# A change to a kernel

A Trainium2 kernel in raw Bass. Each change is traced through the code before it is run; then its result is given, and at the end why.

## The inputs

From the reference program:

~~~python
D_MODEL = 2048
BATCH = 1
SEQ = 256
DEPTH = 2
N_EVEN = (DEPTH + 1) // 2
N_ODD = DEPTH // 2
N_MEM = 256
RMS_EPS = 1e-6
D_FF = 4 * D_MODEL
DN_HEADS = 8
DN_HEAD_DIM = 128
DN_WIDTH = DN_HEADS * DN_HEAD_DIM
DN_CONV = 3
DN_CHUNK = 64
SC_WIDTH = D_MODEL - DN_WIDTH
SC_CONV = 3
EV_IN = 4 * DN_WIDTH + 4 * DN_HEADS + 3 * SC_WIDTH
EV_OUT = DN_WIDTH + SC_WIDTH
DSA_PATTERNS = ((128, 1), (512, 4), (2048, 16))
DSA_GROUPS = len(DSA_PATTERNS)
DSA_HEADS_PER_GROUP = 4
DSA_HEAD_DIM = 128
DSA_HEADS = DSA_GROUPS * DSA_HEADS_PER_GROUP
DSA_QKV = DSA_HEADS * DSA_HEAD_DIM
DSA_OUT = DSA_HEADS_PER_GROUP * DSA_HEAD_DIM
REL_BUCKETS = 32
REL_MAX_DIST = 1024
NEG_INF = -1e30
RW_HEADS = 8
RW_HEAD_DIM = 64
RW_WIDTH = RW_HEADS * RW_HEAD_DIM
RW_DECAY_LORA = 64
RW_AAA_LORA = 64
RW_GATE_LORA = 128
RW_SPLITS = (RW_WIDTH, RW_WIDTH, RW_WIDTH, RW_DECAY_LORA, RW_DECAY_LORA, RW_AAA_LORA, RW_AAA_LORA, RW_GATE_LORA)
RW_IN = sum(RW_SPLITS)
RW_GN_EPS = 64e-5
XA_HEADS = 4
~~~

The reference program's inputs, by name, type and shape:

~~~text
x: float32 [1, 256, 2048]
mem: float32 [1, 256, 2048]
rel_bias: float32 [32, 12]
norm_mix: float32 [2, 2048]
norm_xattn: float32 [2, 2048]
norm_mem: float32 [2, 2048]
norm_ffn: float32 [2, 2048]
xa_wq: float32 [2, 2048, 512]
xa_wk: float32 [2, 2048, 512]
xa_wv: float32 [2, 2048, 512]
xa_wo: float32 [2, 512, 2048]
xa_qn: float32 [2, 128]
xa_kn: float32 [2, 128]
ffn_w1: float32 [2, 2048, 8192]
ffn_w2: float32 [2, 8192, 2048]
ev_w_in: float32 [1, 2048, 7200]
ev_w_out: float32 [1, 2048, 2048]
dn_conv: float32 [1, 3072, 3]
dn_a_log: float32 [1, 2, 8]
dn_dt_bias: float32 [1, 2, 8]
dn_norm: float32 [1, 128]
sc_conv: float32 [1, 1024, 3]
od_w_in: float32 [1, 2048, 6528]
od_w_out: float32 [1, 1024, 2048]
ca_qn: float32 [1, 128]
ca_kn: float32 [1, 128]
rw_mu: float32 [1, 1920]
rw_w0: float32 [1, 2, 512]
rw_w2: float32 [1, 2, 64, 512]
rw_a0: float32 [1, 2, 512]
rw_a2: float32 [1, 2, 64, 512]
rw_g2: float32 [1, 128, 512]
rw_k_k: float32 [1, 512]
rw_k_a: float32 [1, 512]
rw_r_k: float32 [1, 8, 64]
rw_ln_w: float32 [1, 512]
rw_ln_b: float32 [1, 512]
~~~

## The kernel

This version passes the check below. Parts that the changes do not touch are left out, as marked.

~~~python
from contextlib import ExitStack
import concourse.bass as bass
from concourse import mybir
P = 128
D = 2048
S = 256
NT = S // P
KD = D // P
RAW = 4
SPLIT = 4
AHEAD = SPLIT
UNIT = 1024
# ... lines 13 to 21 left out
MULT, ADD, SUB, MAX = ALU.mult, ALU.add, ALU.subtract, ALU.max
DN_H = 8
DN_W = DN_H * P
DSA_G = 3
DSA_HG = 4
DSA_H = DSA_G * DSA_HG
# ... lines 28 to 32 left out
RW_H = 8
RW_N = 64
RW_W = RW_H * RW_N
RW_F = RW_W // P
# ... lines 37 to 52 left out
    at, chunk, unit = {}, 0, 0
    for name, chunks, units in GEMMS:
        at[name] = (chunk, unit)
# ... lines 56 to 58 left out
CONST_COLS = [
# ... lines 60 to 63 left out
PARAM_COLS = [
# ... lines 65 to 72 left out
    at, n = {}, 0
    for name, width in table:
        at[name] = slice(n, n + width)
# ... lines 76 to 79 left out
        self.engine, self.sem, self.n = engine, sem, 0
# ... lines 81 to 84 left out
def build(nc, x_in, mem_in, stream, small, wide, masks, bias_table, rel_bias, bias_line, bias_rows, x_out):
    starts, n_chunks, n_units = gemm_starts()
    C, n_const = columns(CONST_COLS)
    Q, n_param = columns(PARAM_COLS)
    WD, n_wide = columns(WIDE_COLS)
    ctx = ExitStack()
    with ctx:
        def sem(name):
            return ctx.enter_context(nc.semaphore(name))
        at = [1152]
# ... lines 95 to 103 left out
        const = place("const", [P, n_const])
        par = place("par", [P, n_param])
# ... lines 106 to 130 left out
        bank = [ctx.enter_context(nc.psum_tensor(f"bank{i}", [P, 512], F32)) for i in range(8)]
        aux = bank[4:]
# ... lines 133 to 142 left out
        def W(at, *shape):
            return view(work, at, *shape)
        def H(at, *shape):
            return view(hwork, at, *shape)
        def R(at, *shape):
            return view(rwork, at, *shape)
        def M(at, *shape):
            return view(mwork, at, *shape)
# ... lines 151 to 154 left out
        ident = const[:, C["ident"]]
# ... lines 156 to 193 left out
        s_bt_in, s_bias_m, s_bias_s, s_bias_out = (sem(n) for n in ("s_bt_in", "s_bias_m", "s_bias_s", "s_bias_out"))
        s_bias_in = [sem("s_bias_in0"), sem("s_bias_in1")]
        s_bias_line = sem("s_bias_line")
        s_pool_set = sem("s_pool_set")
        s_oss, s_oms0, s_osd0 = (sem(n) for n in ("s_oss", "s_oms0", "s_osd0"))
        s_ok, s_okt, s_okT_a, s_okT_d = (
            sem(n) for n in ("s_ok", "s_okt", "s_okT_a", "s_okT_d"))
        s_ol, s_onm, s_oexp, s_op, s_opt, s_optT, s_opv, s_oyc = (
            sem(n) for n in ("s_ol", "s_onm", "s_oexp", "s_op", "s_opt", "s_optT", "s_opv", "s_oyc"))
        s_tables, s_rw, s_rtanh, s_rwm, s_rlw0, s_lw, s_rgm, s_rgs, s_ram, s_ra, s_rvt, s_rv = (
            sem(n) for n in ("s_tables", "s_rw", "s_rtanh", "s_rwm", "s_rlw0", "s_lw", "s_rgm", "s_rgs", "s_ram", "s_ra", "s_rvt", "s_rv"))
        s_kk0, s_kksq, s_kkm, s_kkms, s_kksd, s_kk, s_kd, s_pr, s_prm, s_bon = (
            sem(n) for n in ("s_kk0", "s_kksq", "s_kkm", "s_kkms", "s_kksd", "s_kk", "s_kd", "s_pr", "s_prm", "s_bon"))
# ... lines 207 to 219 left out
        def wait_chunks_taken(eng, chunk):
            for parity in range(2):
                n = (chunk + 1 - parity) // 2
                if n:
                    eng.wait_ge(s_taken[parity], 2 * n)
# ... lines 225 to 236 left out
        def pe_keep_busy(out, n):
            for _ in range(n):
                nc.tensor.matmul(out[:, 0:256], lhsT=ident, rhs=const[:, 0:256], start=True, stop=True)
# ... lines 240 to 253 left out
        def hi_upto(act, n):
            while next_hi[0] < min(n, n_units):
                write_hi(act, next_hi[0])
                next_hi[0] += 1
        def lo_upto(dve, n):
            while next_lo[0] < min(n, n_units):
                write_lo(dve, next_lo[0])
                next_lo[0] += 1
        class Gemm:
# ... lines 263 to 308 left out
            def column_chunk(self, c, tiles=4, k_ready=None, after_unit=None):
                acc = self.banks(c)
                for i in range(tiles):
                    for j in range(2):
                        n = c * self.per + 2 * i + j
                        w_hi, w_lo = self.unit(n)
                        used = 1
                        if (i, j) == (tiles - 1, 1) and tiles < 4:
                            used += 2 * (4 - tiles)
                            self.unit(n + used - 1)
                        for kk in range(8):
                            k = 8 * j + kk
                            if k_ready and i == 0:
                                k_ready(k)
                            cols = slice(kk * P, (kk + 1) * P)
                            out = acc[i // 2][:, (i % 2) * S:(i % 2 + 1) * S]
                            nc.tensor.matmul(out, lhsT=w_hi[:, cols], rhs=hT_hi[:, k, :], start=k == 0, stop=False)
                            nc.tensor.matmul(out, lhsT=w_hi[:, cols], rhs=hT_lo[:, k, :], start=False, stop=False)
                            m = nc.tensor.matmul(out, lhsT=w_lo[:, cols], rhs=hT_hi[:, k, :], start=False, stop=k == KD - 1)
                        m.then_inc(s_used, used)
                        if after_unit:
                            after_unit(2 * i + j)
        def wide_bank(g, i):
            return bank[2 * (g % 2) + 4 * (i // 2) + i % 2]
        def chunk_done(name, c):
            return starts[name][1] + UNITS_OF[name] * (c + 1)
        def chunk_banks(name, c):
            parity = (starts[name][0] + c) % 2
            return bank[2 * parity:2 * parity + 2], s_taken[parity]
# ... lines 338 to 360 left out
        def pe_norm(pe, name, before=()):
# ... lines 362 to 465 left out
        def pe_hT(pe, name, tiles=KD):
# ... lines 467 to 612 left out
        def pt_out(b):
            t, hp = b // 2, b % 2
            dst = xpT[:, :, 2 * hp:2 * hp + 2, t * P:(t + 1) * P].rearrange("p m i s -> p i m s")
            return dst, aux[b][:, :].rearrange("p (i m s) -> p i m s", i=2, s=P)
        def act_out_cross(act, l, out_name):
# ... lines 618 to 659 left out
            for n, b in enumerate(XB):
                t, hp = b // 2, b % 2
                act.wait_ge(s_xnm, 4 * l + n + 1)
                for i in range(2):
                    j = t * XA_H + 2 * hp + i
                    nc.scalar.activation(xp[:, t, 2 * hp + i, :], aux[b][:, i * S:(i + 1) * S], ACT.Exp,
                                         bias=xa_nm[:, j:j + 1], scale=xa_rq[:, j:j + 1],
                                         accum_out=xa_sum[:, j:j + 1]).then_inc(s_xexp, 1)
# ... lines 668 to 674 left out
            for n, b in enumerate(XB):
# ... lines 676 to 678 left out
                dst, src = pt_out(b)
# ... lines 680 to 695 left out
        def dve_out_cross(dve, l, out_name):
            start = {n: starts[n][1] for n in (out_name, f"mem_k{l}", f"xa_q{l}", f"mem_v{l}")}
            for c in range(4):
                if c == 3 and l == 0:
                    lo_upto(dve, chunk_done(out_name, c) + AHEAD)
                    dve.wait_ge(s_mm, 3)
                    nc.vector.tensor_scalar(mm_ms, mm_ss, 1.0 / D, RMS_EPS, MULT, ADD).then_inc(s_mm, 1)
# ... lines 703 to 756 left out
            for n, b in enumerate(XB):
# ... lines 758 to 760 left out
                dst, src = pt_out(b)
                nc.vector.tensor_copy(dst, src).then_inc(s_xpt_d, 1)
# ... lines 763 to 774 left out
        def dve_add_to_x(dve, name, c):
# ... lines 776 to 778 left out
            for t in range(NT):
                cols = x[:, t, c * 512:(c + 1) * 512]
                nc.vector.tensor_tensor(cols, cols, banks[t][:, :], ADD).then_inc(taken, 1)
# ... lines 782 to 801 left out
        def act_ffn(act, l):
            name = f"ffn{l}"
            hi_upto(act, starts[name][1] + AHEAD)
            def one_turn(turn, last):
                for c in range(FF_CHUNKS):
# ... lines 807 to 812 left out
                    for i in range(4):
                        nc.scalar.activation(relu[:, c % 2, i * S:(i + 1) * S], wide_bank(g, i)[:, S:2 * S],
                                             ACT.Copy).then_inc(s_um, 1)
# ... lines 816 to 819 left out
                    nc.scalar.activation(u_hi[:, 4 * c:4 * c + 4, :].rearrange("p k s -> p (k s)"), relu[:, c % 2],
                                         ACT.Square).then_inc(s_uh, 1)
# ... lines 822 to 828 left out
        def dve_ffn(dve, l):
            name = f"ffn{l}"
            lo_upto(dve, starts[name][1] + AHEAD)
            def one_turn(turn, last):
                for c in range(FF_CHUNKS):
# ... lines 834 to 848 left out
                    for t in range(NT):
                        cols = x[:, t, (c - 4) * 512:(c - 3) * 512]
                        nc.vector.scalar_tensor_tensor(out=cols, in0=banks[t][:, :], scalar=linv[:, t:t + 1], in1=cols,
                                                       op0=MULT, op1=ADD).then_inc(taken, 1)
# ... lines 853 to 932 left out
        def act_inv(act, group, views, between):
            _, Tt, Pm, _, Tf = views
            for level in range(1, LEVELS):
                for d in range(2):
# ... lines 937 to 940 left out
                    nc.scalar.activation(Pm[rows, d], aux[d][rows, 0:4 * HALF].rearrange("p (m n) -> p m n", n=HALF),
                                         ACT.Copy).then_inc(iv_ps, 1)
# ... lines 943 to 1008 left out
        def stat(at, n=32):
# ... lines 1010 to 1018 left out
        FIRST = (0, 1)
# ... lines 1020 to 1026 left out
        def act_rows_hi(act):
            act.wait_ge(s_head_pe, 2)
            nc.scalar.activation(rowsT.rearrange("p d s -> p (d s)"), aux[2][:, :], ACT.Copy).then_inc(s_head_act, 1)
        def dve_rows_lo(dve):
            dst = rowsT.rearrange("p d s -> p (d s)")[32:64]
            dve.wait_ge(s_head_act, 3)
            nc.vector.tensor_tensor(dst, aux[2][32:64, :], f32(dst), SUB).then_inc(s_head_dve, 1)
# ... lines 1034 to 1133 left out
        def pe_delta_pre(pe, hp, d, piece):
# ... lines 1135 to 1143 left out
            if hp == 1 and piece == "kk":
                wait_chunks_taken(pe, after("ev_sc"))
# ... lines 1146 to 1210 left out
        def take_turned(act, dst, first):
            act.wait_ge(s_kvt, first + 4)
            for b in range(4):
                out = dst.rearrange("p t (h e) -> p t h e", e=P)[:, :, 2 * b:2 * b + 2, :]
                nc.scalar.activation(out, aux[b][:, :].rearrange("p (t h e) -> p t h e", t=NT, e=P),
                                     ACT.Copy).then_inc(s_kv_a, 1)
        def act_even(act):
            nc.scalar.activation(ab_hi[:, :], par[:, Q["ab_w"]], ACT.Copy).then_inc(s_abw, 1)
            nc.scalar.activation(eye_r[:, :], ident, ACT.Copy)
            nc.scalar.activation(neg_r.rearrange("p d n -> p (d n)"), const[:, C["neg"]], ACT.Copy)
            nc.scalar.activation(pick[:, :], const[:, C["pick"]], ACT.Copy).then_inc(s_head_act, 1)
            def gates():
# ... lines 1223 to 1227 left out
                nc.scalar.activation(soft, soft, ACT.Ln, bias=1.0).then_inc(s_sp, 1)
            def silu(c):
                act.wait_ge(s_cv, c + 1)
                dst = (dn_qT, dn_kT, dn_vT)[c // 2][:, 4 * (c % 2):4 * (c % 2) + 4, :]
                nc.scalar.activation(dst, conv[c % 2], ACT.Silu).then_inc(s_silu, 1)
            for c in range(6):
# ... lines 1234 to 1240 left out
                for b in range(2):
                    nc.scalar.activation(stage[c % 2][:, 2 * b:2 * b + 2, 1:S + 1],
                                         banks[b][:, :].rearrange("p (h s) -> p h s", s=S), ACT.Copy).then_inc(taken, 1)
# ... lines 1244 to 1255 left out
            def take_cgate(c):
# ... lines 1257 to 1260 left out
                for b in range(2):
                    nc.scalar.activation(cgate[:, 2 * b:2 * b + 2, :], banks[b][:, :].rearrange("p (h s) -> p h s", s=S),
                                         ACT.Copy).then_inc(taken, 1)
            def square_turned(act):
                for b in range(4):
                    act.wait_ge(s_kvt, 9 + b)
                    for t in range(NT):
                        for i in range(2):
                            h = 2 * b + i
                            m = nc.scalar.activation(q_sq[:, t, h], aux[b][:, (2 * t + i) * P:(2 * t + i + 1) * P], ACT.Square,
                                                     accum_out=dn_ms[:, t, h:h + 1])
# ... lines 1272 to 1279 left out
            nc.scalar.activation(ecum, cum, ACT.Exp).then_inc(s_head_act, 1)
# ... lines 1281 to 1283 left out
            nc.scalar.activation(dn_sd, dn_ms, ACT.Sqrt).then_inc(s_head_act, 1)
# ... lines 1285 to 1307 left out
            for b in range(4):
                nc.scalar.activation(hT_hi[:, SC_TILE[b]:SC_TILE[b] + 2, :], yscT[:, 2 * b:2 * b + 2, :], ACT.Copy).then_inc(s_ysp, 1)
            act.wait_ge(s_oms, 1)
            nc.scalar.activation(o_sd, o_ms, ACT.Sqrt).then_inc(s_osd, 1)
            hi_upto(act, starts["ev_out"][1] + AHEAD + 2)
            act.wait_ge(s_o, 4)
            for b in range(4):
                act.wait_ge(s_yt, b + 1)
                nc.scalar.activation(hT_hi[:, DN_TILE[b]:DN_TILE[b] + 2, :], aux[b][:, :].rearrange("p (h s) -> p h s", s=S),
                                     ACT.Copy).then_inc(s_ysp, 1)
            act_out_cross(act, 0, "ev_out")
        def act_delta_pre(act, hp, d):
# ... lines 1320 to 1322 left out
            for m, t, j in each_of(hp, d):
                i_ = nc.scalar.activation(Dm[:, d, m], pre_banks(hp, d)["mask"][:, m * P:(m + 1) * P], ACT.Exp,
                                          bias=ncum[:, t, j:j + 1])
# ... lines 1326 to 1328 left out
            src = pre_banks(hp, d)["cum"][:, :].rearrange("p (i t s) -> p i t s", t=NT, s=P)[:, :, 1 - FIRST[d], :]
            nc.scalar.activation(eg[:, d], src, ACT.Exp).then_inc(s_eg, 1)
# ... lines 1331 to 1333 left out
        def act_delta_tail(act, hp, steps):
            for step in steps:
                ready, src, dst, done = ((s_vn1, 0, vn1, s_vn1s), (s_S, 1, S1, s_Ss), (s_vn2, 1, vn2, s_vn2s))[step]
                act.wait_ge(ready, hp + 1)
                nc.scalar.activation(dst.rearrange("p d i e -> p (d i) e"), four(bank[src]), ACT.Copy).then_inc(done, 1)
# ... lines 1339 to 1353 left out
        def dve_even(dve):
# ... lines 1355 to 1359 left out
            nc.vector.tensor_tensor(ab_lo[:, :], par[:, Q["ab_w"]], f32(ab_hi[:, :]), SUB).then_inc(s_abw, 1)
# ... lines 1361 to 1389 left out
            wait_chunks_taken(dve, after("ev_gate"))
# ... lines 1391 to 1425 left out
            nc.vector.tensor_scalar(dn_ms, dn_ms, 1e-6, None, ADD).then_inc(s_dsq, 1)
# ... lines 1427 to 1476 left out
            nc.vector.tensor_scalar(o_ms, o_ss, 1.0 / P, RMS_EPS, MULT, ADD).then_inc(s_oms, 1)
# ... lines 1478 to 1528 left out
        def pool_delta_values(pool, hp):
            if hp:
                pool.wait_ge(s_o, hp)
            for d in range(2):
                t1, t2 = FIRST[d], 1 - FIRST[d]
                root = slice(8 + 2 * hp, 10 + 2 * hp)
                for dst, src, w in ((vb1, dn_v[:, t1], dn_sd[:, t1, root]), (vb2, dn_v[:, t2], dn_sd[:, t2, root]),
                                    (kd1, dn_k[:, t1], per_dir(kds, t1, d, hp))):
                    v = src[:, 2 * hp * P:(2 * hp + 2) * P].rearrange("p (i e) -> p i e", e=P)
                    m = nc.gpsimd.tensor_tensor(dst[:, d], v, lanes(w, P), MULT)
# ... lines 1539 to 1548 left out
        def pool_even(pool):
            pool_delta_masks(pool, 0)
            for hp in range(DN_GROUPS):
                for level in range(2, MASKS):
                    if hp == 0 and level == 4:
                        wait_chunks_taken(pool, after("ev_sc"))
# ... lines 1555 to 1574 left out
        rel = st[0:NB, 112:112 + DSA_H]
# ... lines 1576 to 1579 left out
            for g in range(DSA_G):
                nc.tensor.matmul(bank[g + 1][0:DSA_HG, :], lhsT=rel[:, g * DSA_HG:(g + 1) * DSA_HG],
                                 rhs=btab[:, g, :], start=True, stop=True).then_inc(s_bias_m, 1)
        def act_bias(act):
            act.dma_start(rel[0:N_BUCKETS], rel_bias).then_inc(s_bt_in, 16)
            act.dma_start(btab, bias_table.rearrange("b (g n) -> b g n", g=DSA_G)).then_inc(s_bt_in, 16)
        def act_bias_out(act):
            for g in range(DSA_G):
                act.wait_ge(s_bias_m, g + 1)
                nc.scalar.activation(brow[:, g, :], bank[g + 1][0:DSA_HG, :], ACT.Copy).then_inc(s_bias_s, 1)
            act.wait_ge(s_bias_s, DSA_G)
            act.dma_start(bias_line.rearrange("(g h) n -> h g n", g=DSA_G), brow).then_inc(s_bias_line, 16)
# ... lines 1592 to 1606 stand in the diff
        def pe_window(pe):
            pe_hT(pe, "mix1")
            q, k, v = (Gemm(pe, n) for n in ("od_q", "od_k", "od_v"))
            def ssq(c):
                taken_of(pe, "od_q", c)
                for t in range(NT):
                    for i in range(4):
                        at = t * DSA_H + 4 * c + i
                        m = nc.tensor.matmul(aux[0][:, at:at + 1], lhsT=oq_sq[:, c % 2, i, t * P:(t + 1) * P],
                                             rhs=ones_col, start=True, stop=True)
                m.then_inc(s_oss, 1)
            q.column_chunk(0)
            q.column_chunk(1)
            ssq(0)
            q.column_chunk(2)
            ssq(1)
            k.row_chunk(0, hT_tile)
            ssq(2)
            k.row_chunk(1, hT_tile)
            k.row_chunk(2, hT_tile)
# ... lines 1627 to 1651 stand in the diff
                for g in range(DSA_G):
                    h = g * DSA_HG + hg
# ... lines 1654 to 1669 stand in the diff
                pe.wait_ge(s_optT, n + 1)
                if n >= 2:
                    pe.wait_ge(s_oyc, n - 1)
                for g in range(DSA_G):
                    for mt in range(NT):
                        h = g * DSA_HG + hg
                        m = nc.tensor.matmul(bank[p][:, 0:P], lhsT=ov[:, mt, h * P:(h + 1) * P],
                                             rhs=oPT[:, p, 2 * g + mt, :], start=g + mt == 0, stop=g + mt == 3)
                m.then_inc(s_opv, 1)
# ... lines 1679 to 1684 stand in the diff
                    pe.wait_ge(s_optT, n)
                for g in range(DSA_G):
                    for mt in range(NT):
                        j = 2 * g + mt
                        m = nc.tensor.transpose(bank[2 + j // 4][:, (j % 4) * P:(j % 4 + 1) * P],
                                                osc[n % 3][:, g, mt * P:(mt + 1) * P], ident)
                m.then_inc(s_opt, 1)
                if n:
                    mix(n - 1)
            mix(len(ITEMS) - 1)
        def act_window(act):
            act.wait_ge(s_gqk, 2)
            for c in range(3):
                banks, taken = chunk_banks("od_q", c)
                hi_upto(act, chunk_done("od_q", c) + AHEAD)
                act.wait_ge(s_used, chunk_done("od_q", c))
                if c == 2:
                    act.wait_ge(s_oss, 1)
                for b in range(2):
                    v = banks[b][:, :].rearrange("p (h s) -> p h s", s=S)
                    nc.scalar.activation(oq_sq[:, c % 2, 2 * b:2 * b + 2, :], v, ACT.Square)
                    nc.scalar.activation(oq[:, 4 * c + 2 * b:4 * c + 2 * b + 2, :], v, ACT.Copy, scale=gca).then_inc(taken, 1)
            for name, dst in (("od_k", ok), ("od_v", ov)):
                for c in range(3):
                    take_row_chunk(act, name, c, lambda t: dst[:, t, c * 512:(c + 1) * 512])
                    if name == "od_v" and c == 0:
                        act.wait_ge(s_oms0, 2)
# ... lines 1712 to 1721 stand in the diff
                for b in range(2):
# ... lines 1723 to 1751 stand in the diff
                nc.scalar.activation(oPT[:, p, 0:4, :], four(bank[2]), ACT.Copy)
                nc.scalar.activation(oPT[:, p, 4:6, :], bank[3][:, 0:256].rearrange("p (m s) -> p m s", s=P),
# ... lines 1754 to 1759 stand in the diff
            nc.vector.tensor_tensor(gca, par[:, Q["ca_qn"]], par[:, Q["ca_kn"]], MULT).then_inc(s_gqk, 1)
            nc.vector.tensor_scalar(mid_w, par[:, Q["rw_mu"]], -1.0, 1.0, MULT, ADD)
            nc.vector.tensor_scalar(side_w, par[:, Q["rw_mu"]], 0.5, None, MULT)
            nc.vector.tensor_scalar(one_ka, par[:, Q["rw_ka"]], -1.0, 1.0, MULT, ADD)
            for s_ in rstage:
                nc.vector.memset(s_[:, :, 0:1], 0.0)
                m = nc.vector.memset(s_[:, :, S + 1:S + 2], 0.0)
            m.then_inc(s_rw, 1)
            for c in range(3):
                lo_upto(dve, chunk_done("od_q", c) + AHEAD)
            for c in range(3):
                lo_upto(dve, chunk_done("od_k", c) + AHEAD)
                taken_of(dve, "od_k", c)
                dve_step(nc.vector.tensor_tensor(ok_sq, ok[:, :, c * 512:(c + 1) * 512], ok[:, :, c * 512:(c + 1) * 512], MULT))
                for t in range(NT):
                    m = nc.vector.reduce_sum(kss[:, t * DSA_H + 4 * c:t * DSA_H + 4 * c + 4],
                                             ok_sq[:, t, :].rearrange("p (h e) -> p h e", e=P), AX_X)
                dve_step(m)
            dve.wait_ge(s_oss, 3)
            nc.vector.tensor_scalar(oms, aux[0][:, 0:24], 1.0 / P, RMS_EPS, MULT, ADD).then_inc(s_oms0, 1)
            nc.vector.tensor_scalar(kms, kss, 1.0 / P, RMS_EPS, MULT, ADD).then_inc(s_oms0, 1)
            lo_upto(dve, chunk_done("od_v", 0) + AHEAD)
            dve.wait_ge(s_osd0, 1)
            dve_step(nc.vector.reciprocal(orq0, osd))
            dve_step(nc.vector.tensor_scalar(orq, orq0, HEAD_SCALE, None, MULT))
            dve_step(nc.vector.reciprocal(krs, ksd))
            kv = ok.rearrange("p t (h e) -> p (t h) e", e=P)
            nc.vector.tensor_tensor(kv, kv, lanes(krs, P), MULT).then_inc(s_ok, 1)
# ... lines 1788 to 1805 stand in the diff
                dve.wait_ge(s_ol, n + 1)
                dve.wait_ge(s_bias_in[t], 16)
                if n >= 3:
                    dve.wait_ge(s_opt, n - 2)
# ... lines 1810 to 1827 stand in the diff
                dve.wait_ge(s_oexp, n + 1)
                dve_step(nc.vector.reciprocal(ors[:, p:p + 1], osum[:, p:p + 1]))
                v = osc[n % 3].rearrange("p g m -> p (g m)")
                nc.vector.tensor_scalar(v, v, ors[:, p:p + 1], None, MULT).then_inc(s_op, 1)
                if n + 2 < len(ITEMS):
                    scores(n + 2)
        rT, krT, vrT, wagT = W(9216, RW_F, S), W(10240, RW_F, S), W(11264, RW_F, S), W(12288, 3, S)
        rstage = [W(13056 + 1032 * i, 4, S + 2) for i in range(2)]
        ln_wb = W(17664, 2, RW_W)
        kk0T, ksqT = (R(1024 * i, RW_F, S) for i in range(2))
        kn_wide = R(2048, NT * RW_H, RW_N)
        kn_ms, kn_sd, kn_r = (st[:, 496 + 16 * i:512 + 16 * i] for i in range(3))
        kkT, rv, lw, gout = W(0, RW_F, S), W(1024, NT, RW_W), W(2048, NT, 2, RW_W), W(4096, NT, RW_W)
        kdT, aT = W(5120, 2, RW_F, S), W(7168, 2, RW_F, S)
        wide_w = R(4096, 2560)
        w2, a2, g2, w0 = (wide_w[:, WD[n]] for n in ("w2", "a2", "g2", "w0"))
        rpr = W(16640, RW_F, S)
        MAT = [V(0, 2, 4, 4, P) for V in (R, H)]
        RA = [V(4096, 2, NT, 2, P) for V in (R, H)]
        btl, ktl = ([V(at, 2, NT, P) for V in (R, H)] for at in (5120, 5632))
        rw_Tt = [R(6144, 2, 4, P), W(11264, 2, 4, P)]
        Fx, BK = H(6144, 2, NT, 3, P), H(7680, 2, 2, P)
# ... lines 1850 to 1863 left out
        def pe_rwkv(pe):
            pe.wait_ge(s_oyc, len(ITEMS))
            pe.wait_ge(s_tables, 48)
            pe.wait_ge(s_rtanh, 1)
            for d in range(2):
                for t in range(NT):
                    nc.tensor.matmul(bank[4 + 2 * d + t][:, :], lhsT=wagT[64 * d:64 * d + 64, 0, t * P:(t + 1) * P],
                                     rhs=w2[64 * d:64 * d + 64, :], start=True, stop=True).then_inc(s_rwm, 1)
            pe.wait_ge(s_kkms, 2)
            for b in range(2):
                for i in range(2):
                    for t in range(NT):
                        at, f = slice((2 * i + t) * P, (2 * i + t + 1) * P), 2 * b + i
                        lengths = kn_wide[:, t * RW_H + 2 * f:t * RW_H + 2 * f + 2, :].rearrange("p h e -> p (h e)")
                        m = nc.tensor.matmul(bank[2 + b][:, at], lhsT=lengths, rhs=ident, start=True, stop=True)
                m.then_inc(s_kkm, 1)
            def learning_rates(fp):
                for d in range(2):
                    for i in range(2):
                        f = 2 * fp + i
                        m = nc.tensor.matmul(bank[d][:, i * S:(i + 1) * S],
                                             lhsT=a2[64 * d:64 * d + 64, f * P:(f + 1) * P],
                                             rhs=wagT[64 * d:64 * d + 64, 1, :], start=True, stop=True)
# ... lines 1887 to 1932 left out
            pe_out_cross(pe, 1, "od_out", 8, hT_tile, lambda k: pe.wait_ge(s_yT, 9 + k // 2),
# ... lines 1934 to 2041 left out
        def act_rwkv(act):
            def learning_rates(f):
                for d in range(2):
                    act.wait_ge(s_ram, 2 * (f // 2) + d + 1)
                    j = Q["rw_a0"].start + 4 * d + f
                    src = bank[d][:, (f % 2) * S:(f % 2 + 1) * S]
                    nc.scalar.activation(aT[:, d, f, :], src, ACT.Sigmoid, bias=par[:, j:j + 1]).then_inc(s_ra, 1)
            learning_rates(0)
            learning_rates(1)
            for d in range(2):
                act.wait_ge(s_rlw0, 2 * d + 2)
                nc.scalar.activation(lw[:, :, d], lw[:, :, d], ACT.Sigmoid).then_inc(s_lw, 1)
            for f in range(2, RW_F):
                learning_rates(f)
            for t in range(NT):
                act.wait_ge(s_rgm, t + 1)
                nc.scalar.activation(gout[:, t, :], bank[2 + t][:, :], ACT.Copy).then_inc(s_rgs, 1)
# ... lines 2059 to 2062 left out
            for f in range(RW_F):
                def between(slot):
# ... lines 2065 to 2072 left out
                    if f + 1 == RW_F and slot == 7:
                        act.wait_ge(s_o, 4 + RW_F - 1)
                        hi_upto(act, starts["od_out"][1] + AHEAD)
                    if f + 1 == RW_F and slot == 10:
                        act.wait_ge(s_oms, RW_F)
                        nc.scalar.activation(norm_of(gsd, 0, 3), norm_of(gms, 0, 3), ACT.Sqrt).then_inc(s_osd, 1)
# ... lines 2079 to 2081 left out
            act.wait_ge(s_o, 4 + RW_F)
            for b in range(2):
                nc.scalar.activation(hT_hi[:, 2 * b:2 * b + 2, :], ycT[:, 2 * b:2 * b + 2, :], ACT.Copy).then_inc(s_ysp, 1)
            for b in range(2):
                if b:
                    act.wait_ge(s_oms, RW_F + 1)
                    nc.scalar.activation(norm_of(gsd, 3, 1), norm_of(gms, 3, 1), ACT.Sqrt).then_inc(s_osd, 1)
                act.wait_ge(s_yt, b + 5)
                nc.scalar.activation(hT_hi[:, 4 + 2 * b:6 + 2 * b, :], aux[b][:, :].rearrange("p (h s) -> p h s", s=S),
                                     ACT.Copy).then_inc(s_ysp, 1)
            act_out_cross(act, 1, "od_out")
        def act_rwkv_pre(act, f, d):
# ... lines 2094 to 2096 left out
            nc.scalar.activation(Fx[:, d, :, 2, :], v[:, :, 0, :], ACT.Exp, scale=KAPPA).then_inc(s_rF, 1)
# ... lines 2098 to 2100 left out
        def act_rwkv_tail(act, f, step):
            c4 = lambda v: v.rearrange("p d i e -> p (d i e)")
            if step == 0:
                act.wait_ge(s_rbt, f + 1)
                nc.scalar.activation(BK.rearrange("p d k c -> p (d k) c"), four(bank[0]), ACT.Copy).then_inc(s_rBK, 1)
            elif step == 1:
                act.wait_ge(s_rz1, f + 1)
                nc.scalar.activation(c4(Z1), bank[1][:, 0:256], ACT.Copy).then_inc(s_rz1s, 1)
            else:
                ready, src, dst, scale, done = ((s_vn1, 1, U1, -1.0, s_vn1s), (s_kS, 1, Z2, 1.0, s_R),
                                                (s_vn2, 0, U2, -1.0, s_vn2s))[step - 2]
                act.wait_ge(ready, f + 5)
                nc.scalar.activation(c4(dst), bank[src][:, 0:256], ACT.Copy, scale=scale).then_inc(done, 1)
        def dve_shift(dve, src, dst, tile0, n):
            for i in range(n):
                m = nc.vector.tensor_scalar(dst[:, i], src[:, i, 1:S + 1], mid_w[:, tile0 + i:tile0 + i + 1], None, MULT)
            dve_step(m)
            for at in (0, 2):
                for i in range(n):
                    m = nc.vector.scalar_tensor_tensor(out=dst[:, i], in0=src[:, i, at:at + S],
                                                       scalar=side_w[:, tile0 + i:tile0 + i + 1], in1=dst[:, i],
                                                       op0=MULT, op1=ADD)
                if at == 0:
                    dve_step(m)
            m.then_inc(s_rw, 1)
        def dve_rwkv(dve):
            dve.wait_ge(s_oyc, len(ITEMS))
            dve.wait_ge(s_tables, 48)
            w0v = w0.rearrange("p (d n) -> p d n", d=2)
            for d in range(2):
                for t in range(NT):
                    dve.wait_ge(s_rwm, 2 * d + t + 1)
                    nc.vector.tensor_tensor(lw[:, t, d, :], bank[4 + 2 * d + t][:, :], w0v[:, d], ADD).then_inc(s_rlw0, 1)
            for b in range(2):
                dve.wait_ge(s_kkm, b + 2)
# ... lines 2136 to 2204 left out
        def dve_rwkv_bonus(dve, step):
            if step == 0:
                dve.wait_ge(s_kd, RW_F)
# ... lines 2208 to 2216 left out
        def dve_rwkv_pre(dve, f, d):
            dve.wait_ge(s_rF, 2 * f + d + 1)
            nc.vector.tensor_tensor(RA[f % 2][:, d, :, 0, :], f_cols(kkT, f), Fx[:, d, :, 1, :], MULT)
            nc.vector.tensor_tensor(RA[f % 2][:, d, :, 1, :], f_cols(rT, f), Fx[:, d, :, 0, :], MULT).then_inc(s_rRA, 1)
# ... lines 2221 to 2251 left out
        def dve_rwkv_variance(dve, f):
# ... lines 2253 to 2255 left out
            nc.vector.tensor_scalar(norm_of(gms, f, 1), norm_of(gvar, f, 1), 1.0 / RW_N, GN_EPS, MULT, ADD).then_inc(s_oms, 1)
# ... lines 2257 to 2262 left out
        def dve_rwkv_norm(dve, f, n, root):
# ... lines 2264 to 2269 left out
            nc.vector.tensor_tensor(Ytok[:, :, own], Ytok[:, :, own], y_add[:, :, own], ADD).then_inc(s_y, 1)
# ... lines 2271 to 2283 left out
        def pool_norm_weights(pool, step):
            row = lambda j: ln_wb[:, j].unsqueeze(1).broadcast_to([P, NT, RW_W])
            if step == 0:
# ... lines 2287 to 2289 left out
                pool.wait_ge(s_tables, 48)
# ... lines 2291 to 2331 left out
        def after(name):
            return starts[name][0] + dict((n, c) for n, c, _ in GEMMS)[name]
        @block.tensor
        def _(pe):
# ... lines 2336 to 2340 left out
            pe.wait_ge(s_tables, 16)
# ... lines 2342 to 2348 left out
        def _(act):
# ... lines 2350 to 2356 left out
            act.wait_ge(s_tables, 16)
# ... lines 2358 to 2360 left out
            wait_chunks_taken(act, after("ffn0"))
# ... lines 2362 to 2365 left out
        def _(dve):
            dve.wait_ge(s_x_in, 16)
            def first_tables():
                nc.vector.tensor_tensor(gqk, par[:, Q["xa_qn"]], par[:, Q["xa_kn"]], MULT).then_inc(s_gqk, 1)
                lo_upto(dve, 2)
            dve_norm(dve, "mix0", 0, first_tables)
            dve.wait_ge(s_tables, 16)
# ... lines 2373 to 2375 left out
            wait_chunks_taken(dve, after("ffn0"))
# ... lines 2377 to 2380 left out
        def _(pool):
            nc.gpsimd.memset(rel[N_BUCKETS:NB], NEG).then_inc(s_pool_set, 1)
            pool.wait_ge(s_load, 32)
            pool.wait_ge(s_tables, 16)
# ... lines 2385 to 2389 left out
    at, n = columns(CONST_COLS)
# ... lines 2391 to 2425 left out
def kernel(**inputs):
# ... lines 2427 to 2432 left out
    rw = a["od_w_in"][0][:, 3 * DSA_H * P:]
# ... lines 2434 to 2464 left out
        elif name in ("ev_qkv", "ev_sc", "od_q", "od_rw", "xa_q0", "xa_q1"):
# ... lines 2466 to 2470 left out
    tiles = lambda v: np.ascontiguousarray(v.reshape(-1, P).T)
    rows = lambda v: np.broadcast_to(v.reshape(1, -1), (P, v.size))
    at, n = columns(PARAM_COLS)
# ... lines 2474 to 2487 left out
    small[:, at["rw_kk"]], small[:, at["rw_ka"]] = tiles(a["rw_k_k"][0]), tiles(a["rw_k_a"][0])
    small[:, at["rw_rk"]] = tiles(a["rw_r_k"][0])
    at, n = columns(WIDE_COLS)
    wide = np.zeros((P, n), np.float32)
# ... lines 2492 to 2506 left out
    scratch = nc.dram_tensor("bias_rows", (DSA_H, P, 512), F32, kind="Internal").ap()
# ... lines 2508 to 2510 left out
~~~

## The check

Each version is built for the chip and then run in the instruction-level simulator with its race detector on. The run must end, and the outputs must be finite and agree with the reference within bounds. A version can fail by a data race, a semaphore race, a deadlock, NaN or inf, wrong values, a read of memory that it has not written, or a refusal by the build. The simulator fills memory that was never written with NaN and refuses most reads of bytes that still belong to an earlier tile.

## Change 1, to the kernel above

~~~diff
--- before.py
+++ after.py
@@ -1592,15 +1592,16 @@
         oq, ok, ov = W(0, DSA_H, S), W(3072, NT, DSA_H * P), W(6144, NT, DSA_H * P)
         oq_sq = W(15120, 2, 4, S)
         ok_sq = W(17168, NT, 512)
-        okT = W(13056, DSA_H, S)
+        okT = M(1024, DSA_H, S)
         osc = [W(16128, DSA_G, S), W(16896, DSA_G, S), R(6656, DSA_G, S)]
-        bias, oPT = H(0, NT, DSA_H, S), H(6144, 2, 6, P)
+        bias, oPT = (W(3072, DSA_H, S), H(3072, DSA_H, S)), H(6144, 2, 6, P)
         ycT = mem_kT[0][:, :, :]
         ost = lambda i: st[:, 128 + 24 * i:152 + 24 * i]
         oms, osd, orq0, orq, kss, kms, ksd, krs = (ost(i) for i in range(8))
         omx, onm, osum, ors = (st[:, 320 + 2 * i:322 + 2 * i] for i in range(4))
         gca = st[:, 328:329]
         ITEMS = [(hg, t) for t in range(NT) for hg in range(DSA_HG)]
+        LENGTHS_AT = 3
         def taken_of(eng, name, c):
             g = starts[name][0] + c
             eng.wait_ge(s_taken[g % 2], 2 * (g // 2 + 1))
@@ -1627,25 +1628,16 @@
             for c in range(3):
                 v.row_chunk(c, hT_tile)
             rw = Gemm(pe, "od_rw")
-            for c in range(4):
-                rw.column_chunk(c, tiles=3 if c == 3 else 4)
-            pe.wait_ge(s_ok, 1)
-            pe.wait_ge(s_oms0, 1)
-            for b in range(6):
-                if b == 4:
-                    taken_of(pe, "od_rw", 2)
-                    pe_keep_busy(chunk_banks("od_rw", 2)[0][0], 9)
-                if b >= 4:
-                    pe.wait_ge((s_okT_a, s_okT_d)[b % 2], (b - 4) // 2 + 1)
-                for i in range(2):
-                    for t in range(NT):
-                        h = 2 * b + i
-                        m = nc.tensor.transpose(aux[b % 4][:, (2 * i + t) * P:(2 * i + t + 1) * P],
-                                                ok[:, t, h * P:(h + 1) * P], ident)
-                m.then_inc(s_okt, 1)
-            pe.wait_ge(s_okT_a, 3)
-            pe.wait_ge(s_okT_d, 3)
-            wait_chunks_taken(pe, after("od_rw"))
+            def turn_keys(batches):
+                for b in batches:
+                    if b >= 4:
+                        pe.wait_ge((s_okT_a, s_okT_d)[b % 2], (b - 4) // 2 + 1)
+                    for i in range(2):
+                        for t in range(NT):
+                            h = 2 * b + i
+                            m = nc.tensor.transpose(aux[b % 4][:, (2 * i + t) * P:(2 * i + t + 1) * P],
+                                                    ok[:, t, h * P:(h + 1) * P], ident)
+                    m.then_inc(s_okt, 1)
             def scores(n):
                 hg, t = ITEMS[n]
                 p = n % 2
@@ -1654,16 +1646,29 @@
                     m = nc.tensor.matmul(aux[2 * p + g // 2][:, (g % 2) * S:(g % 2 + 1) * S],
                                          lhsT=oq[:, h, t * P:(t + 1) * P], rhs=okT[:, h, :], start=True, stop=True)
                 m.then_inc(s_ol, 1)
-            scores(0)
-            scores(1)
-            pe.wait_ge(s_kksq, 1)
-            for t in range(NT):
-                for f in range(RW_F):
-                    m = nc.tensor.matmul(bank[2][:, t * RW_H + 2 * f:t * RW_H + 2 * f + 2],
-                                         lhsT=ksqT[:, f, t * P:(t + 1) * P], rhs=const[:, C["half_cols"]],
-                                         start=True, stop=True)
-            m.then_inc(s_kkm, 1)
-            pe.wait_ge(s_kkms, 1)
+            def lengths(p):
+                pe.wait_ge(s_kksq, 1)
+                for t in range(NT):
+                    for f in range(RW_F):
+                        at = S + t * RW_H + 2 * f
+                        m = nc.tensor.matmul(aux[2 * p + 1][:, at:at + 2], lhsT=ksqT[:, f, t * P:(t + 1) * P],
+                                             rhs=const[:, C["half_cols"]], start=True, stop=True)
+                m.then_inc(s_kkm, 1)
+            def in_rwkv(c, u):
+                if (c, u) == (0, 1):
+                    pe.wait_ge(s_ok, 1)
+                    pe.wait_ge(s_oms0, 1)
+                    turn_keys(range(4))
+                elif (c, u) == (0, 6):
+                    turn_keys(range(4, 6))
+                elif (c, u) == (3, 1):
+                    pe.wait_ge(s_okT_a, 3)
+                    pe.wait_ge(s_okT_d, 3)
+                    scores(0)
+                    scores(1)
+            for c in range(4):
+                rw.column_chunk(c, tiles=3 if c == 3 else 4, after_unit=lambda u, c=c: in_rwkv(c, u))
+            wait_chunks_taken(pe, after("od_rw"))
             def mix(n):
                 hg, t = ITEMS[n]
                 p = n % 2
@@ -1679,6 +1684,8 @@
             for n, (hg, t) in enumerate(ITEMS):
                 if n + 2 < len(ITEMS):
                     pe.wait_ge(s_onm, n + 1)
+                    if n == LENGTHS_AT:
+                        lengths(n % 2)
                     scores(n + 2)
                 pe.wait_ge(s_op, n + 1)
                 if n:
@@ -1712,10 +1719,33 @@
                         nc.scalar.activation(osd, oms, ACT.Sqrt)
                         nc.scalar.activation(ksd, kms, ACT.Sqrt).then_inc(s_osd0, 1)
             act.dma_start(ln_wb.rearrange("p a n -> p (a n)"), wide[:, 2560:3584]).then_inc(s_tables, 16)
+            def load_bias(t):
+                act.wait_ge(s_bias_out, 16)
+                src = bass.AP(bias_rows.tensor, S - 1 - P * t, [[511, P], [P * 512, DSA_H], [1, S]])
+                act.dma_start(bias[t], src).then_inc(s_bias_in[t], 16)
+            def take_keys(b):
+                act.wait_ge(s_okt, b + 1)
+                nc.scalar.activation(okT[:, 2 * b:2 * b + 2, :], aux[b % 4][:, :].rearrange("p (h s) -> p h s", s=S),
+                                     ACT.Copy).then_inc(s_okT_a, 1)
+            def exps(n):
+                p = n % 2
+                act.wait_ge(s_onm, n + 1)
+                v = osc[n % 3].rearrange("p g m -> p (g m)")
+                nc.scalar.activation(v, v, ACT.Exp, bias=onm[:, p:p + 1], accum_out=osum[:, p:p + 1]).then_inc(s_oexp, 1)
             act.wait_ge(s_rw, 1)
             for c in range(4):
                 banks, taken = chunk_banks("od_rw", c)
+                if c == 0:
+                    hi_upto(act, starts["od_rw"][1] + 2 + AHEAD)
+                    take_keys(0)
+                    take_keys(2)
+                elif c == 1:
+                    take_keys(4)
+                    act.wait_ge(s_okt, 6)
+                    load_bias(0)
                 hi_upto(act, min(chunk_done("od_rw", c) + AHEAD, starts["od_out"][1]))
+                if c == 3:
+                    exps(0)
                 act.wait_ge(s_used, chunk_done("od_rw", c))
                 if c >= 2:
                     act.wait_ge(s_rw, c)
@@ -1723,29 +1753,8 @@
                     n = 1 if (c, b) == (3, 1) else 2
                     nc.scalar.activation(rstage[c % 2][:, 2 * b:2 * b + n, 1:S + 1],
                                          banks[b][:, 0:n * S].rearrange("p (h s) -> p h s", s=S), ACT.Copy).then_inc(taken, 1)
-            act.wait_ge(s_bias_out, 16)
-            for t in range(NT):
-                src = bass.AP(bias_rows.tensor, S - 1 - P * t, [[511, P], [P * 512, DSA_H], [1, S]])
-                act.dma_start(bias[:, t], src).then_inc(s_bias_in[t], 16)
-            act.dma_start(wide_w, wide[:, 0:2560]).then_inc(s_tables, 16)
-            act.wait_ge(s_rw, 5)
-            nc.scalar.activation(wagT[:, 0, :], wagT[:, 0, :], ACT.Tanh)
-            nc.scalar.activation(wagT[:, 2, :], wagT[:, 2, :], ACT.Sigmoid).then_inc(s_rtanh, 1)
-            for b in range(0, 6, 2):
-                act.wait_ge(s_okt, b + 1)
-                nc.scalar.activation(okT[:, 2 * b:2 * b + 2, :], aux[b % 4][:, :].rearrange("p (h s) -> p h s", s=S),
-                                     ACT.Copy).then_inc(s_okT_a, 1)
-            act.wait_ge(s_kk0, 1)
-            nc.scalar.activation(ksqT, kk0T, ACT.Square).then_inc(s_kksq, 1)
-            def exps(n):
-                p = n % 2
-                act.wait_ge(s_onm, n + 1)
-                v = osc[n % 3].rearrange("p g m -> p (g m)")
-                nc.scalar.activation(v, v, ACT.Exp, bias=onm[:, p:p + 1], accum_out=osum[:, p:p + 1]).then_inc(s_oexp, 1)
-            act.wait_ge(s_kkms, 1)
-            nc.scalar.activation(kn_sd, kn_ms, ACT.Sqrt).then_inc(s_kksd, 1)
-            exps(0)
             exps(1)
+            load_bias(1)
             for n, (hg, t) in enumerate(ITEMS):
                 p = n % 2
                 act.wait_ge(s_opt, n + 1)
@@ -1754,6 +1763,18 @@
                                      ACT.Copy).then_inc(s_optT, 1)
                 if n + 2 < len(ITEMS):
                     exps(n + 2)
+                if n == 1:
+                    act.dma_start(wide_w, wide[:, 0:2560]).then_inc(s_tables, 16)
+                elif n == LENGTHS_AT - 1:
+                    act.wait_ge(s_kk0, 1)
+                    nc.scalar.activation(ksqT, kk0T, ACT.Square).then_inc(s_kksq, 1)
+                elif n == LENGTHS_AT:
+                    act.wait_ge(s_kkms, 1)
+                    nc.scalar.activation(kn_sd, kn_ms, ACT.Sqrt).then_inc(s_kksd, 1)
+                elif n == 6:
+                    act.wait_ge(s_rw, 5)
+                    nc.scalar.activation(wagT[:, 0, :], wagT[:, 0, :], ACT.Tanh)
+                    nc.scalar.activation(wagT[:, 2, :], wagT[:, 2, :], ACT.Sigmoid).then_inc(s_rtanh, 1)
                 act.wait_ge(s_opv, n + 1)
                 nc.scalar.activation(ycT[:, hg, t * P:(t + 1) * P], bank[p][:, 0:P], ACT.Copy).then_inc(s_oyc, 1)
         def dve_window(dve):
@@ -1788,18 +1809,12 @@
             for c in range(1, 3):
                 lo_upto(dve, chunk_done("od_v", c) + AHEAD)
             dve.wait_ge(s_rw, 1)
-            for c, dst in enumerate((rT, krT, vrT, wagT)):
-                lo_upto(dve, min(chunk_done("od_rw", c) + AHEAD, starts["od_out"][1]))
-                taken_of(dve, "od_rw", c)
-                dve_shift(dve, rstage[c % 2], dst, 4 * c, 3 if c == 3 else 4)
-            for f in range(RW_F):
-                j = Q["rw_kk"].start + f
-                m = nc.vector.tensor_scalar(kk0T[:, f, :], krT[:, f, :], par[:, j:j + 1], None, MULT)
-            m.then_inc(s_kk0, 1)
-            dve.wait_ge(s_rw, 5)
-            for b in range(1, 6, 2):
+            def take_keys(b):
                 dve.wait_ge(s_okt, b + 1)
                 nc.vector.tensor_copy(okT[:, 2 * b:2 * b + 2, :], aux[b % 4][:, :].rearrange("p (h s) -> p h s", s=S)).then_inc(s_okT_d, 1)
+            def shifted(c):
+                taken_of(dve, "od_rw", c)
+                dve_shift(dve, rstage[c % 2], (rT, krT, vrT, wagT)[c], 4 * c, 3 if c == 3 else 4)
             def scores(n):
                 hg, t = ITEMS[n]
                 p, own = n % 2, osc[n % 3]
@@ -1810,18 +1825,36 @@
                 for g in range(DSA_G):
                     h = g * DSA_HG + hg
                     m = nc.vector.scalar_tensor_tensor(out=own[:, g, :], in0=aux[2 * p + g // 2][:, (g % 2) * S:(g % 2 + 1) * S],
-                                                       scalar=orq[:, t * DSA_H + h:t * DSA_H + h + 1], in1=bias[:, t, h, :],
+                                                       scalar=orq[:, t * DSA_H + h:t * DSA_H + h + 1], in1=bias[t][:, h, :],
                                                        op0=MULT, op1=ADD)
+                if n == LENGTHS_AT + 2:
+                    dve.wait_ge(s_kkm, 1)
+                    nc.vector.tensor_scalar(kn_ms, aux[2 * p + 1][:, S:S + 16], 1e-6, None, ADD).then_inc(s_kkms, 1)
                 dve_step(m)
                 dve_step(nc.vector.reduce_max(omx[:, p:p + 1], own.rearrange("p g m -> p (g m)"), AX_X))
                 nc.vector.tensor_scalar(onm[:, p:p + 1], omx[:, p:p + 1], -1.0, None, MULT).then_inc(s_onm, 1)
+            lo_upto(dve, starts["od_rw"][1] + 3 + AHEAD)
+            take_keys(1)
+            take_keys(3)
+            lo_upto(dve, chunk_done("od_rw", 0) + AHEAD)
+            shifted(0)
+            take_keys(5)
+            for c in (1, 2):
+                lo_upto(dve, chunk_done("od_rw", c) + AHEAD)
+                shifted(c)
+            lo_upto(dve, min(chunk_done("od_rw", 3) + AHEAD, starts["od_out"][1]))
             scores(0)
-            dve.wait_ge(s_kkm, 1)
-            nc.vector.tensor_scalar(kn_ms, bank[2][:, 0:16], 1e-6, None, ADD).then_inc(s_kkms, 1)
             scores(1)
             for n, (hg, t) in enumerate(ITEMS):
                 p = n % 2
                 if n == 2:
+                    shifted(3)
+                    for f in range(RW_F):
+                        j = Q["rw_kk"].start + f
+                        m = nc.vector.tensor_scalar(kk0T[:, f, :], krT[:, f, :], par[:, j:j + 1], None, MULT)
+                    m.then_inc(s_kk0, 1)
+                    dve.wait_ge(s_rw, 5)
+                elif n == LENGTHS_AT + 2:
                     dve.wait_ge(s_kksd, 1)
                     dve_step(nc.vector.reciprocal(kn_r, kn_sd))
                     nc.vector.tensor_copy(kn_wide, kn_r.unsqueeze(2).broadcast_to([P, NT * RW_H, RW_N])).then_inc(s_kkms, 1)
~~~

### Trace

Step 1. The hunks in order.
- Views: `okT` moves from W(13056) to M(1024). `bias` splits into W(3072) and H(3072). `LENGTHS_AT = 3` is new.
- PE: key transposes and scores 0 and 1 move into the od_rw chunks through `after_unit`. `lengths` moves from bank[2] to aux[2p+1] columns 256:272, at item 3.
- ACT: `load_bias(0)`, `take_keys` and `exps(0)` move into the od_rw loop. The wide_w load, ksqT, kn_sd and tanh/sigmoid move into the items loop.
- DVE: takes, shifts and scores are interleaved. shifted(3) and kk0T move to n==2, kn_ms into scores(5), kn_wide to n==5.

Step 2. Extents in work. `bias[0]` is 3072 + 12*256 = 3072..6144, exactly the bytes of `ok`. `ov` begins at 6144 and `oq` ends at 3072. Is `ok` dead when the DMA lands? ACT does `act.wait_ge(s_okt, 6)` before `load_bias(0)`. Six increments are six transpose batches, the last readers, and PE had waited `s_ok` 1 before them, so DVE's reads and scaling are also ordered. No overlap in time.

Step 3. `bias[1]` is H(3072..6144), and `oPT` starts at 6144. The od_rw matmuls still read hT_hi and hT_lo, whose placement is not printed. `load_bias(1)` follows ACT's `wait_ge(s_used, chunk_done("od_rw", 3))`, so every od_rw matmul is complete. Its readers, items 4 to 7, wait `s_bias_in[t]` 16.

Step 4. `okT` at M(1024..4096). The size of mwork and its earlier tenants are left out. `ycT` is mem_kT[0], also unprinted, and of 4*256 = 1024 elements. If it starts at M(0) the two are adjacent. The printed lines neither show a clash nor exclude one.
With okT gone from 13056, rstage (13056..15120) stays intact until shifted(3) at n==2. osc[0] and osc[1] begin at 16128, above it. They overlap oq_sq and ok_sq: PE's oq_sq reads are behind DVE's `s_oss` 3, and ok_sq is DVE's own, its writes and reduces behind the semaphore waits inside `dve_step`.

Step 5. First od_rw chunk, with od_rw's first unit called 0. The slot waits of the split are unprinted; four slots are assumed from SPLIT. ACT writes hi units 0..5, needing unit 1 used. DVE writes lo up to unit 6, needing unit 2 used.
PE finishes units 0 and 1, waits `s_ok` and `s_oms0`, and transposes batches 0..3 without needing a take. DVE raised both before its od_rw work. ACT takes 0 and 2 and goes on to hi 11; PE proceeds to unit 2, then DVE gets lo 6 and takes 1 and 3.
After unit 6 PE needs `s_okT_a` 1 and `s_okT_d` 1. ACT's take precedes its hi 6. DVE's take comes after lo 6, which needs only hi 6 and unit 2 used. Both arrive, so there is no cycle.

Step 6. Chunks 1 and 2. ACT takes batch 4, waits okt 6, starts bias 0 and writes hi to 19. DVE completes shifted(0), giving s_rw 2, takes batch 5 (s_okT_d 3), then writes lo to 19. ACT's c=2 copy wants `s_rw` 2; its c=3 copy into rstage[1] wants 3, given by shifted(1).
Could `s_bias_out` be late? Its producer is left out. ACT now waits for it at c==1 rather than after od_rw, which remains open.

Step 7. Chunk 3. PE after unit 25 waits takes 3 and 3, both made during chunk 1, and issues scores 0 and 1. ACT's hi 31 and DVE's lo 31 need unit 27 used; PE reaches that without DVE's scores. PE's last `unit(n + used - 1)` asks for unit 31, which is written.
DVE then makes scores(0), onm 1. ACT runs exps(0), then waits s_used and copies rstage. PE's `wait_chunks_taken` follows. Once DVE's lo 31 is written, exps(0) needs only ol 1 and bias 0, so nothing circular appears.

Step 8. PSUM in od_rw. Accumulators sit in banks 0..3, transposes and scores in 4..7. At u=6 an accumulation is open in a low bank; the Trainium skill's PSUM page makes `first_mm` clear only its own bank, so that sum survives. `oms` read aux[0] before `s_oms0` 1, awaited by PE. Transposes 4 and 5 reuse aux[0] and aux[1] after their takes. Scores 0 and 1 wait for all six.

Step 9. Items 0 and 1. PE at n=0 waits onm 1 and overwrites aux[0..1]. DVE scores(2) writes osc[2] only after ol 3, hence after od_rw. ACT's exps(1) awaits onm 2, which DVE issues before its loop. The wide_w load at n==1 fills R(4096..6656), ending where osc[2] starts. `s_tables` still totals 48.

Step 10. Item 2. DVE's shifted(3) needs the c=3 taken count, raised before ACT's loop. kk0T reads krT from shifted(1), with several `dve_step` calls between. s_rw reaches 5. DVE then needs oexp 3, issued by ACT in n=0, and makes scores(4), onm 5. ACT in n=2 runs exps(4), finds kk0 1 and raises kksq 1 before waiting opv 3.

Step 11. Item 3. PE waits onm 4, then kksq 1; neither needs PE's item 3. `lengths(1)` writes aux[3][:, 256:272]; scores(5) uses aux[2] and aux[3] columns 0:256. The later start flags clear bits, not data, and every matmul there is single, so lengths survive.
DVE scores(5) waits ol 6 and kkm 1, then reads those columns with p=1. ACT waits kkms 1 after exps(5), then raises kksd; DVE consumes it at n==5.

Step 12. The removed `pe.wait_ge(s_kkms, 1)` guarded bank[2]. What guards aux[3] now? PE's next writer, scores(7), waits `s_onm` 6, produced later on DVE than the kn_ms read. The Trainium skill calls VectorE's queue strict FIFO, and the semaphore waits inside `dve_step` also lie between. In pe_rwkv `s_kkms` 2 still follows kn_wide.

Step 13. The last items. ACT at n=6 has no exps left, awaits s_rw 5 (long met) and makes rtanh. PE's rwkv waits it. DVE's lw writes over bias[0] sit behind `s_oyc` 8. Pool's uses of W(3072..6144) are left out, so only DVE's are closed here. scores(7) at n=5 needs `s_opt` 5, PE's transpose of item 4, already issued.

Step 14. No fault was met in the printed order. The riskiest new access is okT in mwork, whose tenants are unprinted. Among traced ones it is the bias[0] load over ok, closed by `act.wait_ge(s_okt, 6)`. The forecast is a pass, with doubt on mwork, `s_bias_out` and Pool's hidden use of work.

Verdict before the run: it passes the check (chance of passing: 76 in 100).

### Result

The version passed the check.

## Why change 1 passed

A near version failed with a data race:

~~~text
PsumBankConflict: PSUM bank conflict (core 0): DVE READ(bank3) and the earlier Activation READ(bank3) both use PSUM bank 3, partitions 0-31, and nothing orders them: the earlier instruction is Activation instruction #1042 and engine DVE is only synchronized with Activation instructions through #1039.
Prior Instruction I-13868 : ACT Activation out=[dt.float32@hwork_66_set+7424:[[8192, 128], [1, 256]]] in=[dt.float32@bank3_set:[[512, 128], [1, 256]], 0, 1, 0] func=ActivationFunctionType.Copy  update:S[s_optT]++1
[cut]
~~~

From that version to this one:

~~~diff
--- before.py
+++ after.py
@@ -1647,10 +1647,10 @@
                                          lhsT=oq[:, h, t * P:(t + 1) * P], rhs=okT[:, h, :], start=True, stop=True)
                 m.then_inc(s_ol, 1)
-            def lengths():
+            def lengths(p):
                 pe.wait_ge(s_kksq, 1)
                 for t in range(NT):
                     for f in range(RW_F):
                         at = S + t * RW_H + 2 * f
-                        m = nc.tensor.matmul(bank[3][:, at:at + 2], lhsT=ksqT[:, f, t * P:(t + 1) * P],
+                        m = nc.tensor.matmul(aux[2 * p + 1][:, at:at + 2], lhsT=ksqT[:, f, t * P:(t + 1) * P],
                                              rhs=const[:, C["half_cols"]], start=True, stop=True)
                 m.then_inc(s_kkm, 1)
@@ -1683,8 +1683,8 @@
                 m.then_inc(s_opv, 1)
             for n, (hg, t) in enumerate(ITEMS):
-                if n == LENGTHS_AT:
-                    lengths()
                 if n + 2 < len(ITEMS):
                     pe.wait_ge(s_onm, n + 1)
+                    if n == LENGTHS_AT:
+                        lengths(n % 2)
                     scores(n + 2)
                 pe.wait_ge(s_op, n + 1)
@@ -1828,4 +1828,7 @@
                                                        scalar=orq[:, t * DSA_H + h:t * DSA_H + h + 1], in1=bias[t][:, h, :],
                                                        op0=MULT, op1=ADD)
+                if n == LENGTHS_AT + 2:
+                    dve.wait_ge(s_kkm, 1)
+                    nc.vector.tensor_scalar(kn_ms, aux[2 * p + 1][:, S:S + 16], 1e-6, None, ADD).then_inc(s_kkms, 1)
                 dve_step(m)
                 dve_step(nc.vector.reduce_max(omx[:, p:p + 1], own.rearrange("p g m -> p (g m)"), AX_X))
@@ -1852,7 +1855,4 @@
                     m.then_inc(s_kk0, 1)
                     dve.wait_ge(s_rw, 5)
-                elif n == LENGTHS_AT + 1:
-                    dve.wait_ge(s_kkm, 1)
-                    nc.vector.tensor_scalar(kn_ms, bank[3][:, S:S + 16], 1e-6, None, ADD).then_inc(s_kkms, 1)
                 elif n == LENGTHS_AT + 2:
                     dve.wait_ge(s_kksd, 1)
~~~

The easiest place to break is the new home of the key lengths. PSUM conflicts count read against read, even at disjoint columns: the message shows two reads, the diff shows that DVE's columns are other ones, and the Trainium skill's PSUM page measures such pairs on the chip.

The near version put the sums in `bank[3][:, at:at + 2]`, and DVE read `bank[3][:, S:S + 16]`. ACT reads columns 0:256 of that bank for `oPT[:, p, 4:6, :]`, and nothing orders the two. The message's hwork offset 7424 is 6144 + 768 + 512, so p is 1; likely item 3, against DVE's read at `LENGTHS_AT + 1`.

This version writes `aux[2 * p + 1][:, at:at + 2]` with p = 1, so aux[3]. In `act_window`, the printed lines after the od_v chunks never read aux[3]: the `take_keys` batches 0, 2 and 4 use aux[0] and aux[2], and its item copies read banks 0 to 3. That leaves PE and DVE. PE calls `lengths(n % 2)` after `pe.wait_ge(s_onm, n + 1)`, value 4, so DVE has finished scores(3) from aux[3]. DVE reads after `dve.wait_ge(s_kkm, 1)`. PE's scores(7) waits `s_onm` 6, which DVE raises after the `kn_ms` read.

The trace in hindsight. Steps 11 and 12 decided it: they order PE's writes and DVE's reads of aux[3] on both sides. The trace did not ask whether ACT also reads the bank that DVE reads for `kn_ms`, which is the near version's fault; choosing aux[3] removes it. Step 5 assumed four split slots. Steps 4, 6 and 13 left the mwork tenants, the producer of `s_bias_out` and Pool's use of work to unprinted lines. The run finds no fault in these in the simulator; no chip run is shown.

To carry over. When a small result moves into the spare columns of a PSUM bank, list every engine that reads or writes that bank on the same partitions, and find an ordering for each pair of engines, reads against reads included.
